# A change to a kernel

A Trainium2 kernel in raw Bass. Each change is traced through the code before it is run; then its result is given, and at the end why.

## The inputs

From the reference program:

~~~python
D_MODEL = 2048
BATCH = 1
SEQ = 256
DEPTH = 1
CHUNK = 64
Q_BLOCK = 128
PLE_DIM = 256
FOX_HEADS = 8
FOX_HEAD_DIM = D_MODEL // 16
GLA_HEADS = 4
GLA_KEY_DIM = D_MODEL // 16
GLA_VAL_DIM = D_MODEL // 8
GLA_GATE_RANK = 16
GLA_GATE_TAU = 16.0
D_FF = ((8 * D_MODEL // 3 + 255) // 256) * 256
EPS = 1e-6
FOX_W = FOX_HEADS * FOX_HEAD_DIM
GLA_KW = GLA_HEADS * GLA_KEY_DIM
GLA_VW = GLA_HEADS * GLA_VAL_DIM
IN_SPLITS = (FOX_W, FOX_W, FOX_W, FOX_HEADS, GLA_KW, GLA_KW, GLA_VW, GLA_VW, GLA_GATE_RANK)
D_IN = sum(IN_SPLITS)
kernel_name = "hybrid_fox_gla_macaron_ple"
_drawn_inputs = setup_inputs
def setup_inputs(seed: int = 0) -> dict:
    key = jax.random.key(seed)
    ks = iter(jax.random.split(key, 32))
    f32 = jnp.float32
    def w(shape, fan_in):
        return jax.random.normal(next(ks), (DEPTH,) + shape, f32) * (fan_in ** -0.5)
    def gain(shape):
        return 1.0 + 0.05 * jax.random.normal(next(ks), shape, f32)
    def bias(shape, mean=0.0, std=0.01):
        return mean + std * jax.random.normal(next(ks), shape, f32)
    return {
        "x": jax.random.normal(next(ks), (BATCH, SEQ, D_MODEL), f32),
        "p": jax.random.normal(next(ks), (DEPTH, BATCH, SEQ, PLE_DIM), f32),
        "ffn1_norm": gain((DEPTH, D_MODEL)),
        "ffn1_w_gate": w((D_MODEL, D_FF), D_MODEL),
        "ffn1_w_up": w((D_MODEL, D_FF), D_MODEL),
        "ffn1_w_down": w((D_FF, D_MODEL), D_FF),
        "mix_norm": gain((DEPTH, D_MODEL)),
        "w_in": w((D_MODEL, D_IN), D_MODEL),
        "fox_forget_bias": bias((DEPTH, FOX_HEADS), mean=3.0, std=0.1),
        "gla_gate_up": w((GLA_GATE_RANK, GLA_KW), GLA_GATE_RANK),
        "gla_gate_bias": bias((DEPTH, GLA_KW)),
        "gla_head_norm": gain((DEPTH, GLA_VAL_DIM)),
        "w_branch_fox": w((FOX_W, D_MODEL), FOX_W),
        "w_branch_gla": w((GLA_VW, D_MODEL), GLA_VW),
        "w_merge_gate": w((D_MODEL, 2 * D_MODEL), D_MODEL),
        "b_merge_gate": bias((DEPTH, 2 * D_MODEL)),
        "w_out": w((D_MODEL, D_MODEL), D_MODEL),
        "ffn2_norm": gain((DEPTH, D_MODEL)),
        "ffn2_w_gate": w((D_MODEL, D_FF), D_MODEL),
        "ffn2_w_up": w((D_MODEL, D_FF), D_MODEL),
        "ffn2_w_down": w((D_FF, D_MODEL), D_FF),
        "ple_norm": gain((DEPTH, D_MODEL)),
        "w_ple_proj": w((PLE_DIM, D_MODEL), PLE_DIM),
        "w_ple_gate": w((D_MODEL, D_MODEL), D_MODEL),
        "final_norm": gain((D_MODEL,)),
    }
def setup_inputs(seed=0):
    import zlib
    import numpy as np
    out = dict(_drawn_inputs(seed))
    spreads = {}
    factors = {'fox_forget_bias': 43.144,
     'gla_gate_bias': 8.0,
     'gla_head_norm': 4.05,
     'b_merge_gate': 8.0,
     'ffn2_norm': 3.282,
     'ple_norm': 143.998}
    for name, (base, spread) in spreads.items():
        noise = np.random.default_rng([zlib.crc32(name.encode()), seed]).standard_normal(out[name].shape)
        drawn = base * np.exp(spread * noise) if base else spread * noise
        out[name] = __import__('jax').numpy.asarray(drawn.astype(out[name].dtype))
    for name, factor in factors.items():
        out[name] = (out[name] * factor).astype(out[name].dtype)
    return out
~~~

## The kernel

This version passes the check below. Parts that the changes do not touch are left out, as marked.

~~~python
from collections import namedtuple
from contextlib import ExitStack
import numpy as np
import concourse.bass as bass
from concourse import mybir
P = 128
F32 = mybir.dt.float32
F32R = mybir.dt.float32r
ALU = mybir.AluOpType
ACT = mybir.ActivationFunctionType
AX_X = mybir.AxisListType.X
TOK = 256
TT = TOK // P
D = 2048
KD = D // P
FF = 5632
PARTS = (4, 4, 3)
PLE = 256
HEADS = 8
DH = 128
GH = 4
DK = 128
# ... lines 23 to 25 left out
CHUNK = 64
EPS = 1e-6
COLS = 512
BK = 2
RING = 4
NEG = -3.0e38
FQ, FK, FV, GQ, GK, GV, GR = 0, 8, 16, 24, 28, 32, 40
SLABS = 48
# ... lines 34 to 41 left out
US, HS = 3, 3
QUADS = 4
TALL = 5
HID = 16
FULL = 2
# ... lines 47 to 49 left out
def ffn_pairs():
    pairs, j = [], 0
    for part, ups in enumerate(PARTS):
        kt0 = 4 * sum(PARTS[:part])
# ... lines 54 to 57 left out
PAIR = ffn_pairs()
PAIRS = len(PAIR)
# ... lines 60 to 84 left out
    pair = PAIR[stage[0].pair]
# ... lines 86 to 88 left out
def padded(n):
    return -(-n // RING) * RING
PHASES = {
# ... lines 92 to 99 stand in the diff
    for name, (n, nb) in PHASES.items():
        block[name], group[name] = b, g
        b += n * nb if nb else padded(ffn_items(name)) + (FIRST_BLOCKS if name == "ffn1" else 0)
        g += n
    turn, t = {}, 0
    for name, n in TURNS.items():
        turn[name] = t
# ... lines 107 to 109 left out
def ring_order(stage_of_item, size, first):
    count = len(stage_of_item)
    skips = (size - 1 - first - (count - 1)) % size
    skip_at = [stage_of_item.index(i) for i in SKIP_STAGES[:skips]]
    order, at = [], first
# ... lines 115 to 121 left out
    counts, steps, stages, after = {"raw": [0] * TALL, "trio": [0] * US}, 0, {}, {}
    for name, first in FIRST.items():
# ... lines 124 to 130 left out
        slot, at, made, trio_of = 0, b0, [], {}
# ... lines 132 to 159 left out
        after[block[NEXT_OF[name]]] = (raw_free[0:2], split_after)
    return stages, after
def build(nc, x, x_turned, all_gains, p, ffn1_up, ffn1_w_down, w_in,
# ... lines 163 to 165 left out
    BLOCK, GROUP, TURN, END = starts()
# ... lines 167 to 174 left out
        first = blk - blk % RING
        return AFTER[first][1][blk % RING // 2] if first in AFTER else blk - RING + 1
    ADDED = {}
    for name, first in FIRST.items():
# ... lines 179 to 181 left out
    ROWS = {"down1": GROUP["ffn1"] + 2 * (PAIRS - 2), "out": GROUP["out"], "down2": GROUP["ffn2"] + 2 * (PAIRS - 2)}
# ... lines 183 to 187 left out
        first = (US + sum(down_shared(part) for part in range(len(PARTS)))) * (name == "ffn2")
# ... lines 189 to 191 left out
    with ExitStack() as ctx:
        def sb(name, shape, dt=F32):
            return ctx.enter_context(nc.sbuf_tensor(name, shape, dt))
        def shared(*views):
            size, made = 0, []
            for name, shape, dt in views:
                with nc.sbuf_tensor(name, shape, dt) as made_one:
# ... lines 199 to 210 left out
        x_hi, x_lo = x_both[:, 0:KD, :], x_both[:, KD:, :]
        slab_r, slab = shared(("slab_r", [P, SLABS, TOK], F32R), ("slab", [P, SLABS, TT, P], F32))
        gates, y_r, more1, more1_r = shared(("gates", [P, 8, TT, COLS], F32), ("y_r", [P, 2 * KD, TOK], F32R),
                                            ("more1", [P, 16, COLS], F32), ("more1_r", [P, 16, COLS], F32R))
# ... lines 215 to 219 left out
        scratch = sb("scratch", [P, TT, COLS])
        ident = sb("ident", [P, P])
# ... lines 222 to 224 left out
        gains = sb("gains", [P, 4 * KD + 2])
# ... lines 226 to 237 left out
        qk_t = in_room(1024, 2 * TOK)
# ... lines 239 to 272 left out
        hid_full = slab[:, 2 * HID + 4 * HS:2 * HID + 4 * HS + 4, :, :].rearrange("p (u a) b c -> p u a (b c)", u=FULL)
# ... lines 274 to 279 left out
        thin_flat = gates[:, 6, :, :].rearrange("p t c -> p (t c)")
        thin_raw = thin_flat[:, 0:KD * THIN].rearrange("p (k c) -> p k c", k=KD)
        thin_w = y_r[:, 0:8, :].rearrange("p a (b c) -> p (a b) c", c=P)
        gate_up = gates[0:RANK + 1, 5, 0, :]
        down_t = gates[0:32, 5, 1, 0:TOK]
        embedding = ple_room[:, 0:4, :, :]
# ... lines 286 to 295 stand in the diff
        trio_full = [sem(f"trio_full{i}") for i in range(US)]
        steps_made, parts_copied, combined = sem("steps_made"), sem("parts_copied"), sem("combined")
        half_done = sem("half_done")
# ... lines 299 to 303 left out
        read_out = sem("read_out")
        turned = sem("turned")
        turned_hi = sem("turned_hi")
        turned_lo = sem("turned_lo")
# ... lines 308 to 327 left out
        fox_turned, fox_qk, fox_biased, fox_scored = (sem(n) for n in ("fox_turned", "fox_qk", "fox_biased", "fox_scored"))
# ... lines 329 to 438 left out
        def _(pool):
# ... lines 440 to 522 left out
            pool.dma_start(p_tm, p[0, 0].rearrange("(t p) c -> p t c", p=P)).then_inc(tail_full, 16)
            pool.wait_ge(multiplied, BLOCK["ple"])
# ... lines 525 to 531 left out
        def _(act):
# ... lines 533 to 537 left out
            def split(blk, slot, full):
                act.wait_ge(raw_full[slot], 32 * full)
                if not isinstance(blk, int) or blk >= RING:
                    act.wait_ge(multiplied, split_after(blk) if isinstance(blk, int) else blk - RING + 1)
                nc.scalar.activation(w_hi[:, slot, :, :], raw[:, slot, :, :], ACT.Copy).then_inc(hi_split, 1)
            def splits(blk, j0, j1, full=None):
                for j in range(j0, j1):
                    if full is None:
# ... lines 546 to 561 stand in the diff
                if t == TT - 1:
                    made.then_inc(sumsq_done, 1)
            def square(c):
                for t in range(TT):
                    square_tile(c, t)
            def silu(after, name, pair):
                act.wait_ge(multiplied, after)
                banks = banks_of(name, pair)
                if UP_TURN[name] + 2 * PAIR[pair].n > TURNS["x"]:
                    act.wait_ge(turned, UP_TURN[name] + 2 * PAIR[pair].n - TURNS["x"])
                for ct in range(2):
                    for t in range(TT):
                        last = nc.scalar.activation(scratch[:, t, ct * TOK:(ct + 1) * TOK], banks[2 * ct + t][:, 0:TOK], ACT.Silu,
                                                    scale=rstd[:, t:t + 1])
# ... lines 576 to 588 left out
            def copy_parts(name, pair):
# ... lines 590 to 593 left out
                banks = banks_of(name, pair)
# ... lines 595 to 597 left out
                nc.scalar.activation(m5_copy, banks[2][:, :], ACT.Copy).then_inc(parts_copied, 1)
            split_sums_so_far = [0]
            def split_sums(name, pair, u):
                n = sum_number(name, pair, u)
                act.wait_ge(sums_made, n + 1)
                nc.scalar.activation(sums_of(pair, u)[0], m1_copy.rearrange("p (s c) -> p s c", s=4), ACT.Copy).then_inc(sums_hi, 1)
                split_sums_so_far[0] = n + 1
            def turn_hidden(name, pair):
# ... lines 606 to 615 stand in the diff
                    for k, it in enumerate(stage):
                        split_item(name, it)
                        if k == 0 and shared_units(name, i):
                            copy_parts(name, i)
                        if k == 1 and i > 0 and PAIR[i - 1].kind == "up":
# ... lines 621 to 631 left out
                        if i + 1 in LAST_UP and k == sum_made_at(i) + 4 and shared_units(name, i + 2) == HS:
                            split_sums(name, i + 2, 1)
                        if i in LAST_UP and k == 3:
# ... lines 635 to 641 stand in the diff
            def turn_rows(name, c, hi, gain):
                act.wait_ge(read_out, ROWS[name] + c + 1)
# ... lines 644 to 650 stand in the diff
                    made.then_inc(turned_hi, 1)
                return made
            act.dma_start(x_t[:, 0:BK, :], x_turned[:, 0:BK, :]).then_inc(x_t_full[0], 16)
            act.dma_start(gains[:], all_gains).then_inc(gains_full, 16)
            act.wait_ge(warm_ready, 1)
            nc.scalar.activation(row_inv[:, 0:1], warm[:, 0:1], ACT.Copy)
            b = BLOCK["ffn1"]
            act.wait_ge(first_raw, 16)
            nc.scalar.activation(w_hi[:, 0, 0, :], raw[:, 0, 0, :], ACT.Copy).then_inc(first_hi, 1)
# ... lines 660 to 663 left out
            nc.scalar.activation(w_hi[:, 0, 1, :], raw[:, 0, 1, :], ACT.Copy).then_inc(hi_split, 1)
# ... lines 665 to 683 left out
            def project_out(after, bank, slab0, func=ACT.Copy):
                act.wait_ge(multiplied, after)
                for t in range(TT):
                    last = nc.scalar.activation(slab[:, bass.ds(slab0, 4), t, :],
                                                acc[bank + t][:, :].rearrange("p (s c) -> p s c", s=4),
                                                func, scale=rstd[:, t:t + 1])
# ... lines 690 to 708 left out
            nc.scalar.activation(thin_w[:, :, THIN_FOX:THIN_FOX + HEADS], thin_raw[:, :, 0:HEADS], ACT.Copy).then_inc(thin_hi_done, 1)
# ... lines 710 to 716 left out
            nc.scalar.activation(thin_rows[:], fox_bank[0][:, 0:TOK], ACT.Copy).then_inc(thin_copied, 1)
# ... lines 718 to 727 left out
            nc.scalar.activation(thin_rows[0:HEADS, :], fox_bank[0][0:HEADS, 0:TOK], ACT.Copy, scale=-1.0).then_inc(cum_copied, 1)
# ... lines 729 to 739 left out
            for t in range(TT):
                nc.scalar.activation(scratch[:, t, :], fox_bank[t][:, :], ACT.Exp, scale=1.0 / TAU)
            nc.scalar.activation(decay[:], turn_bank[0][:, 0:4 * GH], ACT.Exp, scale=1.0 / TAU).then_inc(suffix_exp, 1)
            splits(start, 7, 8)
            def fox_qk_copy(head):
                act.wait_ge(fox_turned, head + 1)
                nc.scalar.activation(qk_t[:, 0:TOK], fox_bank[0][:, 0:TOK], ACT.Copy, scale=DH ** -0.5)
                nc.scalar.activation(qk_t[:, TOK:], fox_bank[0][:, TOK:], ACT.Copy).then_inc(fox_qk, 1)
            def fox_exponentials(head):
                act.wait_ge(fox_max, head + 1)
                for n, sl in enumerate((slice(0, P), slice(P, 3 * P))):
                    last = nc.scalar.activation(probs[:, sl], probs[:, sl], ACT.Exp, bias=neg_max[:, n:n + 1],
                                                accum_out=row_sum[:, n:n + 1])
                last.then_inc(fox_exp, 1)
            def fox_probs_copy(head):
                act.wait_ge(fox_probs_turned, head + 1)
                nc.scalar.activation(probs_t[:], fox_bank[0][:, 0:3 * P], ACT.Copy).then_inc(fox_probs_t, 1)
            def fox_result(head):
                act.wait_ge(fox_mixed, head + 1)
                nc.scalar.activation(slab_r[:, FQ + head, :], fox_bank[1][:, 0:TOK], ACT.Copy).then_inc(fox_y_hi, 1)
            def gla_queries(pair):
                act.wait_ge(gla_q_turned, pair + 1)
                nc.scalar.activation(gq_t[:], turn_bank[0][:, :].rearrange("p (h c) -> p h c", h=2), ACT.Copy,
                                     scale=DK ** -0.5).then_inc(gla_q_ready, 1)
# ... lines 764 to 769 left out
            def gla_result(n):
# ... lines 771 to 773 left out
                for d in range(2):
                    s = GR + 4 * pair + d
                    last = nc.scalar.activation(slab_r[:, s:s + 3:2, t * P:(t + 1) * P], turned_y[:, :, d, :], ACT.Copy,
                                                scale=gains[:, 4 * KD + d:4 * KD + d + 1])
# ... lines 778 to 799 left out
                fox_exponentials(g)
            def gate_sigmoid(n):
                nc.scalar.activation(gates[:, n, :, :], gates[:, n, :, :], ACT.Sigmoid).then_inc(sigmoid_done, 1)
# ... lines 803 to 809 stand in the diff
                splits(start, 0, 2)
                if c == 0:
# ... lines 812 to 814 left out
                if c == 0:
                    fox_result(7)
                    act.wait_ge(read_out, GROUP["merge"] + 8)
# ... lines 818 to 841 left out
            def ple_gate(c):
                _, _, first, banks = next(x for x in PLE_GROUPS if x[:2] == ("G", c))
# ... lines 844 to 846 left out
                for t in range(TT):
                    nc.scalar.activation(scratch[:, t, :], ple_banks[banks][t][:, :], ACT.Sigmoid,
                                         scale=rstd[:, t:t + 1]).then_inc(sigmoid_done, 1)
            def ple_embedding(c):
                _, _, first, banks = next(x for x in PLE_GROUPS if x[:2] == ("E", c))
# ... lines 852 to 890 left out
            for t in range(TT):
                act.wait_ge(last_gate, t + 1)
                nc.scalar.activation(scratch[:, t, :], ple_banks[PLE_GROUPS[-1][3]][t][:, :], ACT.Sigmoid,
                                     scale=rstd[:, t:t + 1]).then_inc(sigmoid_done, 1)
# ... lines 895 to 902 left out
            act.dma_start(out_tm[:, 1, 0:COLS], h[:, 1, 0:COLS]).then_inc(stored, 16)
            act.wait_ge(out_ready_dve, 3 * TT)
            act.dma_start(out_tm[:, 1, COLS:2 * COLS], h[:, 1, COLS:2 * COLS]).then_inc(stored, 16)
        @block.vector
        def _(dve):
# ... lines 908 to 912 left out
            def split(blk, slot):
                dve.wait_ge(hi_split, blk + 1)
                nc.vector.tensor_tensor(w_lo[:, slot, :, :], raw[:, slot, :, :], w_hi[:, slot, :, :].bitcast(F32),
                                        ALU.subtract).then_inc(lo_split, 1)
# ... lines 917 to 934 stand in the diff
                nc.vector.tensor_scalar(meansq[:], meansq[:], 1.0 / D, EPS, ALU.mult, ALU.add).then_inc(meansq_done, 1)
            silus = [0]
            def hidden_out(name, pair):
                banks = banks_of(name, pair)
                for ct in range(2):
                    silus[0] += 1
                    dve.wait_ge(silu_done, silus[0])
                    for t in range(TT):
                        part = scratch[:, t, ct * TOK:(ct + 1) * TOK]
                        last = nc.vector.scalar_tensor_tensor(out=part, in0=banks[2 * ct + t][:, TOK:], scalar=rstd[:, t:t + 1],
                                                              in1=part, op0=ALU.mult, op1=ALU.mult)
                    last.then_inc(read_out, 1)
            def turn_hidden(name, pair):
# ... lines 948 to 956 stand in the diff
                for of, to in zip(raw_parts(name, it), lo_parts(name, it)):
                    n = of.shape[1]
                    last = nc.vector.tensor_tensor(to, of, hi_quad(name, it.quad)[:, at:at + n, :].bitcast(F32), ALU.subtract)
                    at += n
                last.then_inc(lo_split, item_counts(name, it))
            def make_steps(name, it):
# ... lines 963 to 970 left out
                nc.vector.tensor_tensor(t4, w21, q[:, 3, :], ALU.subtract).then_inc(steps_made, 1)
# ... lines 972 to 980 left out
            def make_sums(name, pair, u, hi=None, lo=None):
                if last_added[0] > 0:
                    dve.wait_ge(combined, last_added[0])
                if PAIR[pair].kind == "down":
                    first_up = sum(PARTS[:PAIR[pair].part])
                    dve.wait_ge(turned_lo, UP_TURN[name] + 2 * first_up + u + 1)
# ... lines 987 to 991 left out
                to = m1_copy.rearrange("p (s c) -> p s c", s=4)
# ... lines 993 to 996 left out
                nc.vector.tensor_tensor(to[:, 3, :], a12, to[:, 1, :], ALU.subtract).then_inc(sums_made, 1)
                dve.wait_ge(sums_made, sum_number(name, pair, u) + 1)
            def split_sums(name, pair, u):
# ... lines 1000 to 1002 left out
                nc.vector.tensor_tensor(to_lo, m1_copy.rearrange("p (s c) -> p s c", s=4), to_hi.bitcast(F32),
                                        ALU.subtract).then_inc(sums_lo, 1)
                dve.wait_ge(sums_lo, n + 1)
            def add_rows(c, banks, factor):
                for t in range(TT):
                    rows = h[:, t, COLS * c:COLS * (c + 1)]
                    last = nc.vector.scalar_tensor_tensor(out=rows, in0=banks[t][:, :], scalar=factor,
                                                          in1=rows, op0=ALU.mult, op1=ALU.add)
                last.then_inc(read_out, 1)
            def rows_out(c, after, factor):
                dve.wait_ge(multiplied, after)
# ... lines 1014 to 1020 stand in the diff
                    for k, it in enumerate(stage):
                        if k + 1 < len(stage) and stage[k + 1].kind == "A" and not steps_early(stage, k + 1):
# ... lines 1023 to 1050 left out
                        if i in LAST_UP and k == 2:
                            u = shared_units(name, i + 1) - 1
                            make_sums(name, i + 1, u, slab_r[:, 0:HID, :], slab_r[:, HID:2 * HID, :])
                        if i + 1 in LAST_UP and k == sum_made_at(i) + 4 and shared_units(name, i + 2) == HS:
                            split_sums(name, i + 2, 1)
                        if i in LAST_UP and k == 3:
# ... lines 1057 to 1063 stand in the diff
                dve.wait_ge(half_done, 1 if name == "ffn1" else 2)
                add_rows(2, banks_of(name, PAIRS - 1)[0:2], 0.5)
            def x_part(kt):
                return nc.vector.scalar_tensor_tensor(out=x_lo[:, kt, :], in0=x_t[:, kt, :], scalar=gains[:, kt:kt + 1],
                                                      in1=x_hi[:, kt, :].bitcast(F32), op0=ALU.mult, op1=ALU.subtract)
# ... lines 1069 to 1078 left out
            dve.wait_ge(turned_hi, 1)
            x_part(1).then_inc(turned_lo, 1)
            for j in range(1, FIRST_BLOCKS):
                if j % 2 == 0:
                    unit = j // 2
                    dve.wait_ge(turned_hi, unit + 1)
                    x_part(BK * unit)
                    x_part(BK * unit + 1).then_inc(turned_lo, 1)
# ... lines 1087 to 1230 left out
            def branch_a_out(c, after):
# ... lines 1232 to 1235 left out
                last.then_inc(read_out, 1)
            def branch_b_out(c, after):
                dve.wait_ge(multiplied, after)
                dve.wait_ge(sigmoid_done, 2 * c + 2)
                for t in range(TT):
                    last = nc.vector.tensor_tensor(gates[:, 4 + c, t, :], acc[2 + t][:, :], gates[:, 4 + c, t, :], ALU.mult)
                after_own(last)
                nc.vector.tensor_tensor(gates[:, c, :, :], gates[:, c, :, :], gates[:, 4 + c, :, :], ALU.add).then_inc(read_out, 1)
# ... lines 1244 to 1250 stand in the diff
                splits(start, 0, 2)
                if c == 0:
                    gla_mean(3)
# ... lines 1254 to 1290 left out
            def ple_out(c):
                dve.wait_ge(embedded, c + 1)
                columns = slice(COLS * c, COLS * (c + 1))
# ... lines 1294 to 1316 left out
            nc.vector.tensor_scalar(meansq[:], meansq[:], 1.0 / D, EPS, ALU.mult, ALU.add).then_inc(means_begun, 1)
            dve.wait_ge(means_begun, 1)
            for t in range(TT):
                rows = h[:, t, 3 * COLS:]
                dve.wait_ge(sigmoid_done, 8 + TT * 3 + t + 1)
                after_own(nc.vector.tensor_tensor(scratch[:, t, :], embedding[:, 3, t, :], scratch[:, t, :], ALU.mult))
                nc.vector.tensor_tensor(rows, rows, scratch[:, t, :], ALU.add).then_inc(final_rows, 1)
                dve.wait_ge(final_rows, t + 1)
                nc.vector.tensor_tensor(embedding[:, 3, t, :], rows, final_gain[:, 3 * COLS:], ALU.mult).then_inc(gained, 1)
# ... lines 1326 to 1328 left out
                for c in (2, 3, 1):
                    nc.vector.tensor_scalar(h[:, t, COLS * c:COLS * (c + 1)], embedding[:, c, t, :], rstd[:, t:t + 1],
                                            None, ALU.mult).then_inc(out_ready_dve, 1)
        @block.tensor
        def _(pe):
            def blocks(blk, bank, hi, lo, j0, j1, nb, slot0=None, tiles=None, banks=None):
                for j in range(j0, j1):
# ... lines 1336 to 1339 left out
                    for k in range(BK):
                        kt = BK * j + k
                        for t in range(TT):
                            tok = slice(t * P, (t + 1) * P)
                            to = (banks or acc[bank:bank + TT])[t][:, :]
                            nc.tensor.matmul(to, hi(kt)[:, tok], w_hi[:, slot, k, :], start=kt == 0, stop=False)
                            nc.tensor.matmul(to, hi(kt)[:, tok], w_lo[:, slot, k, :], start=False, stop=False)
                            last = nc.tensor.matmul(to, lo(kt)[:, tok], w_hi[:, slot, k, :], start=False,
                                                    stop=kt == BK * nb - 1)
                    last.then_inc(multiplied, 1)
            def bank_free(group):
# ... lines 1351 to 1377 stand in the diff
                nc.tensor.matmul(to, x, w_rest, start=False, stop=False, skip_group_check=primed)
                return nc.tensor.matmul(to, x_rest, w, start=False, stop=stop, skip_group_check=primed)
            def plain_part(name, it, ct, hi, lo, primed):
                banks, whole, rest = banks_of(name, it.pair), hi_quad(name, it.quad), lo_parts(name, it)[0]
                for k in range(BK):
                    for t in range(TT):
                        tok, kt = slice(t * P, (t + 1) * P), BK * it.unit + k
# ... lines 1385 to 1388 left out
            def shared_products(name, it, hi, lo):
                banks, whole = banks_of(name, it.pair), hi_quad(name, it.quad)
                rest = [part[:, n, :] for part in lo_parts(name, it) for n in range(part.shape[1])]
                first, second = BK * it.unit, BK * it.unit + 1
# ... lines 1393 to 1405 left out
            def tiles_of(first_turn):
                return lambda j: pe.wait_ge(turned_lo, first_turn + j + 1)
            hidden_of = of(slab_r, slab_r, 0, HID)
            def feed_forward(name, x_pair, first_rows=None, p_turn=False):
                down_turn = "down" + name[-1]
                for n, stage in enumerate(STAGES[name]):
# ... lines 1412 to 1416 left out
                    for k, it in enumerate(stage):
                        operand = x_pair if PAIR[it.pair].kind == "up" else hidden_of
                        pe.wait_ge(lo_split, it.at + 1)
                        if it.kind == "A":
                            if it.unit == 0 and i > 0:
                                pe.wait_ge(read_out, GROUP[name] + 2 * i)
                                if hidden_turned:
                                    pe.wait_ge(turned_lo, hidden_turned)
# ... lines 1425 to 1428 left out
                        if it.kind == "S":
                            if PAIR[i].kind == "down" and hidden_turned and it.unit >= PAIR[i].units - 2:
                                pe.wait_ge(turned_lo, hidden_turned)
# ... lines 1432 to 1440 left out
                            for ct in range(2):
                                if name == "ffn2" and n == 0 and k == 0:
                                    pe.wait_ge(read_out, GROUP[name] - 1 + ct)
                                if name == "ffn2" and n == 0 and ct == 0:
                                    pe.wait_ge(turned_lo, TURN["out"] + it.unit + 1)
# ... lines 1446 to 1450 left out
                            turn_hidden(name, i - 1)
                        if i == PAIRS - 1 and k == 1:
# ... lines 1453 to 1459 stand in the diff
                turn_rows(down_turn, 2)
            x_of = of(x_hi, x_lo)
            def first_tiles(kt, hi, w):
                for t in range(TT):
                    made = nc.tensor.matmul(acc[t][:, :], hi[:, kt, t * P:(t + 1) * P], w[:, 0, kt, :],
                                            start=kt == 0 and hi is x_hi and w is w_hi, stop=False)
# ... lines 1466 to 1476 left out
            pe.wait_ge(turned_hi, 1)
# ... lines 1478 to 1480 left out
            pe.wait_ge(turned_lo, 1)
            first_tiles(1, x_lo, w_hi).then_inc(multiplied, 1)
            for j in range(1, FIRST_BLOCKS):
                unit, ct = j // 2, j % 2
                pe.wait_ge(turned_lo, unit + 1)
                pe.wait_ge(lo_split, j + 1)
                for k in range(BK):
                    for t in range(TT):
                        tok, kt = slice(t * P, (t + 1) * P), BK * unit + k
# ... lines 1490 to 1495 left out
            def after_rows(name, phase, hi_lo):
                start = BLOCK[phase]
                tiles = tiles_of(TURN[name])
# ... lines 1499 to 1518 left out
            for t in range(TT):
                to, rows = fox_bank[1][:, t * P:t * P + P // 2], thin_rows[:, t * P:(t + 1) * P]
# ... lines 1521 to 1541 left out
            nc.tensor.matmul(sums[:, P:TOK], log_f[:, 1, :], up_to[:], start=False, stop=True).then_inc(cum_mult, 1)
# ... lines 1543 to 1557 left out
            def fox_turn(head):
                if head > 0:
                    pe.wait_ge(fox_probs_t, head)
                else:
                    pe.wait_ge(suffix_exp, 1)
                    pe.wait_ge(read_out, GROUP["project"] + 10)
                for n, s in enumerate((FQ + head, FK + head)):
                    for t in range(TT):
                        at = n * TOK + t * P
                        last = nc.tensor.transpose(fox_bank[0][:, at:at + P], slab[:, s, t, :], ident[:])
                last.then_inc(fox_turned, 1)
            def fox_scores(head):
                pe.wait_ge(fox_qk, head + 1)
                if head > 0:
                    pe.wait_ge(fox_y_lo, head)
                s0, s1 = fox_bank[1][:, 0:P], fox_bank[1][:, P:3 * P]
                nc.tensor.matmul(s0, qk_t[:, 0:P], qk_t[:, TOK:TOK + P], start=True, stop=True)
                nc.tensor.matmul(s1, qk_t[:, P:TOK], qk_t[:, TOK:], start=True, stop=True).then_inc(fox_scored, 1)
# ... lines 1576 to 1595 left out
            def gla_products(n):
# ... lines 1597 to 1603 left out
                for hh in range(2):
                    hd = 2 * pair + hh
                    for half in range(2):
                        rows = slice(half * CHUNK, (half + 1) * CHUNK)
# ... lines 1608 to 1610 left out
            def gla_read_states(n):
                t = n % 2
                pe.wait_ge(gla_state, 2 * n + 2)
                for hh in range(2):
                    for half in range(2):
                        rows = slice(half * CHUNK, (half + 1) * CHUNK)
# ... lines 1617 to 1630 left out
            for g in range(8):
                start, bank = b + 8 * g, 2 * (g % 2)
# ... lines 1633 to 1648 left out
                blocks(start, bank, *x_of, 6, 8, 8)
                fox_mix(g)
            b, g0 = BLOCK["branch"], GROUP["branch"]
            fox_of, gla_of = of(slab_r, slab_r, FQ, FK), of(slab_r, slab_r, GR, GV)
            def turn_merged(c):
# ... lines 1654 to 1660 stand in the diff
                tiles = (lambda j: pe.wait_ge(fox_y_lo, 2 * j + 2)) if c == 0 else None
                blocks(start, 0, *fox_of, 0, 2, 4, tiles=tiles)
                if c == 0:
                    gla_turn_result(3)
                blocks(start, 0, *fox_of, 2, 3, 4, tiles=tiles)
# ... lines 1666 to 1671 left out
                tiles = (lambda j: pe.wait_ge(gla_y_lo, 2 if j < 2 else 4)) if c == 0 else None
                blocks(start + 4, 2, *gla_of, 0, 4, 4, tiles=tiles)
            b, g0o = BLOCK["out"], GROUP["out"]
            for c in range(4):
                start, bank = b + 8 * c, 2 * (c % 2)
                bank_free(g0o + c)
                tiles = tiles_of(TURN["branch"]) if c == 0 else None
# ... lines 1679 to 1687 left out
            p_of = of(p_hi, p_lo)
            for kind, c, first, banks in PLE_GROUPS:
                start, at = BLOCK["ple"] + first, ple_banks[banks]
                if kind == "E":
# ... lines 1692 to 1704 stand in the diff
                    blocks(start, 0, *y_of, 0, 8 if c < 3 else 4, 8, tiles=tiles_of(TURN["down2"]) if c == 0 else None,
                           banks=at)
            for t in range(TT):
                tok = slice(t * P, (t + 1) * P)
# ... lines 1709 to 1721 left out
def laid_out(inputs):
# ... lines 1723 to 1727 left out
    half = COLS // 2
    for ffn in ("ffn1", "ffn2"):
        both = np.stack([given[f"{ffn}_w_gate"][0].reshape(UNITS, BK, P, -1, 2, half),
                         given[f"{ffn}_w_up"][0].reshape(UNITS, BK, P, -1, 2, half)], axis=5)
# ... lines 1732 to 1748 left out
~~~

## The check

Each version is built for the chip and then run in the instruction-level simulator with its race detector on. The run must end, and the outputs must be finite and agree with the reference within bounds. A version can fail by a data race, a semaphore race, a deadlock, NaN or inf, wrong values, a read of memory that it has not written, or a refusal by the build. The simulator fills memory that was never written with NaN and refuses most reads of bytes that still belong to an earlier tile.

## Change 1, to the kernel above

~~~diff
--- before.py
+++ after.py
@@ -92,8 +92,8 @@
     "ffn1": (2 * PAIRS, None), "project": (12, 8), "merge": (8, 8), "branch": (8, 4), "out": (4, 8),
     "ffn2": (2 * PAIRS, None), "ple": (4, 9),
 }
-PLE_GROUPS = (("E", 0, 0, "acc0"), ("E", 1, 1, "fox"), ("G", 0, 2, "acc2"), ("E", 2, 10, "fox"),
-              ("G", 1, 11, "acc0"), ("E", 3, 19, "fox"), ("G", 2, 20, "acc2"), ("G", 3, 28, "acc0"))
+PLE_GROUPS = (("E", 0, 0, "acc0"), ("E", 1, 1, "acc2"), ("G", 0, 2, "acc0"), ("E", 2, 10, "acc2"),
+              ("G", 1, 11, "fox"), ("E", 3, 19, "acc2"), ("G", 2, 20, "acc0"), ("G", 3, 28, "fox"))
 TURNS = {"x": 8, "up1": 22, "down1": 8, "branch": 8, "out": 8, "up2": 22, "p": 1, "down2": 8}
 def starts():
     block, group, b, g = {}, {}, 0, 0
@@ -286,10 +286,18 @@
         final_gain = ple_room[:, 4:6, :, :].rearrange("p g t c -> p (g t c)")
         p_tm = slab[:, 12:14, :, :].rearrange("p a b c -> p (a b c)").rearrange("p (t c) -> p t c", t=TT)
         p_hi, p_lo = slab_r[:, 14:16, :], slab_r[:, 28:30, :]
-        acc = [ctx.enter_context(nc.psum_tensor(f"acc{i}", [P, COLS], F32)) for i in range(4)]
-        turn_bank = [ctx.enter_context(nc.psum_tensor(f"turn{i}", [P, COLS], F32)) for i in range(2)]
-        fox_bank = [ctx.enter_context(nc.psum_tensor(f"fox{i}", [P, COLS], F32)) for i in range(2)]
+        x_set = ctx.enter_context(nc.psum_tensor("acc", [P, 4, COLS], F32))
+        y_set = ctx.enter_context(nc.psum_tensor("turn", [P, 4, COLS], F32))
+        acc = [x_set[:, i, :] for i in range(4)]
+        turn_bank, fox_bank = [y_set[:, i, :] for i in range(2)], [y_set[:, 2 + i, :] for i in range(2)]
         x_banks, y_banks = acc, [*turn_bank, *fox_bank]
+        HALF = P // 2
+        def in_halves(ap):
+            return ap.rearrange("p (n h c) -> p h n c", h=2, c=HALF)
+        def turned_halves(banks, first, count):
+            return banks[:, :, HALF * first:HALF * (first + count)].rearrange("p h (n c) -> p h n c", c=HALF)
+        def set_of(name, pair):
+            return x_set if banks_of(name, pair) is x_banks else y_set
         def banks_of(name, pair):
             return x_banks if pair % 2 == 0 else y_banks
         tall_full = [sem(f"tall_full{i}") for i in range(TALL)]
@@ -546,16 +554,15 @@
                         split(blk + j, (blk + j) % RING, filled(blk + j))
                     else:
                         split(blk + j, j % RING, full + j // RING)
-            def turn_gained(t, hi, kt, gain):
+            def turn_gained(t, n, hi, kt, gain):
                 act.wait_ge(turned, t + 1 - TURNS["x"])
                 for k in range(2):
-                    last = nc.scalar.activation(hi[:, kt + k, :], turn_bank[t % 2][:, k * TOK:(k + 1) * TOK],
+                    last = nc.scalar.activation(in_halves(hi[:, kt + k, :]), turned_halves(y_set[:, 2 * n:2 * n + 2, :], 2 * k, 2),
                                                 ACT.Copy, scale=gains[:, gain + kt + k:gain + kt + k + 1])
                 last.then_inc(turned_hi, 1)
-            def turn_plain(t, bank, out_ap):
+            def turn_plain(t, n, out_ap):
                 act.wait_ge(turned, t + 1 - TURNS["x"])
-                nc.scalar.activation(out_ap, turn_bank[bank][:, :].rearrange("p (k c) -> p k c", k=2), ACT.Copy)\
-                    .then_inc(turned_hi, 1)
+                nc.scalar.activation(in_halves(out_ap.rearrange("p k c -> p (k c)")), turned_halves(y_set[:, 2 * n:2 * n + 2, :], 0, 4), ACT.Copy).then_inc(turned_hi, 1)
             def square_tile(c, t):
                 made = nc.scalar.activation(scratch[:, t, :], h[:, t, COLS * c:COLS * (c + 1)], ACT.Square,
                                             accum_out=sumsq[:, t, c:c + 1])
@@ -606,10 +613,10 @@
                 for ct in range(2):
                     t = UP_TURN[name] + 2 * PAIR[pair].n + ct
                     act.wait_ge(turned, t + 1 - TURNS["x"])
-                    kt, bank = PAIR[pair].kt0 + 2 * ct, banks_of(name, pair)[2 * ct][:, :].rearrange("p (k c) -> p k c", k=2)
+                    kt, halves = PAIR[pair].kt0 + 2 * ct, turned_halves(set_of(name, pair)[:, 2 * ct:2 * ct + 2, :], 0, 4)
                     if kt < BK * FULL:
-                        nc.scalar.activation(hid_full[:, kt // BK, :, :], bank, ACT.Copy)
-                    nc.scalar.activation(slab_r[:, kt:kt + 2, :], bank, ACT.Copy).then_inc(turned_hi, 1)
+                        nc.scalar.activation(in_halves(hid_full[:, kt // BK, :, :].rearrange("p k c -> p (k c)")), halves, ACT.Copy)
+                    nc.scalar.activation(in_halves(slab_r[:, kt:kt + 2, :].rearrange("p k c -> p (k c)")), halves, ACT.Copy).then_inc(turned_hi, 1)
             def feed_forward(name, normed, hi, gain, rows=None, p_turn=False):
                 for n, stage in enumerate(STAGES[name]):
                     i = FIRST[name] + n
@@ -635,7 +642,7 @@
                             split_sums(name, i + 1, shared_units(name, i + 1) - 1)
                         if i == PAIRS - 1 and k == 3:
                             if p_turn:
-                                turn_plain(TURN["p"], TURN["p"] % 2, p_hi)
+                                turn_plain(TURN["p"], 0, p_hi)
                             turn_rows("down" + name[-1], 0, hi, gain)
                         if i == PAIRS - 1 and k == 5:
                             turn_rows("down" + name[-1], 1, hi, gain)
@@ -644,7 +651,7 @@
                 act.wait_ge(sumsq_done, 4 * {"down1": 1, "out": 2, "down2": 3}[name] + c)
                 square(c)
                 for k in range(2):
-                    turn_gained(TURN[name] + 2 * c + k, hi, 4 * c + 2 * k, gain)
+                    turn_gained(TURN[name] + 2 * c + k, k, hi, 4 * c + 2 * k, gain)
             def x_part(kt):
                 made = nc.scalar.activation(x_hi[:, kt, :], x_t[:, kt, :], ACT.Copy, scale=gains[:, kt:kt + 1])
                 if kt % BK == BK - 1:
@@ -803,7 +810,7 @@
             def turn_merged(c):
                 for k in range(2):
                     t = TURN["branch"] + 2 * c + k
-                    turn_plain(t, t % 2, x_hi[:, 4 * c + 2 * k:4 * c + 2 * k + 2, :])
+                    turn_plain(t, k, x_hi[:, 4 * c + 2 * k:4 * c + 2 * k + 2, :])
             b = BLOCK["branch"]
             for c in range(4):
                 start = b + 8 * c
@@ -917,18 +924,22 @@
             def splits(blk, j0, j1, slot0=None):
                 for j in range(j0, j1):
                     split(blk + j, (blk + j) % RING if slot0 is None else (slot0 + j) % RING)
-            def turn_gained(t, hi, lo, kt, gain):
+            def turn_gained(t, n, hi, lo, kt, gain):
                 dve.wait_ge(turned_hi, t + 1)
                 for k in range(2):
-                    last = nc.vector.scalar_tensor_tensor(
-                        out=lo[:, kt + k, :], in0=turn_bank[t % 2][:, k * TOK:(k + 1) * TOK],
-                        scalar=gains[:, gain + kt + k:gain + kt + k + 1], in1=hi[:, kt + k, :].bitcast(F32),
-                        op0=ALU.mult, op1=ALU.subtract)
+                    for tok in range(TT):
+                        tokens = slice(tok * P, (tok + 1) * P)
+                        last = nc.vector.scalar_tensor_tensor(
+                            out=lo[:, kt + k, tokens].rearrange("p (h c) -> p h c", h=2),
+                            in0=y_set[:, 2 * n:2 * n + 2, HALF * (2 * k + tok):HALF * (2 * k + tok + 1)],
+                            scalar=gains[:, gain + kt + k:gain + kt + k + 1],
+                            in1=hi[:, kt + k, tokens].bitcast(F32).rearrange("p (h c) -> p h c", h=2),
+                            op0=ALU.mult, op1=ALU.subtract)
                 last.then_inc(turned_lo, 1)
-            def turn_plain(t, bank, hi_ap, lo_ap):
+            def turn_plain(t, n, hi_ap, lo_ap):
                 dve.wait_ge(turned_hi, t + 1)
-                nc.vector.tensor_tensor(lo_ap, turn_bank[bank][:, :].rearrange("p (k c) -> p k c", k=2),
-                                        hi_ap.bitcast(F32), ALU.subtract).then_inc(turned_lo, 1)
+                nc.vector.tensor_tensor(in_halves(lo_ap.rearrange("p k c -> p (k c)")), turned_halves(y_set[:, 2 * n:2 * n + 2, :], 0, 4),
+                                        in_halves(hi_ap.bitcast(F32).rearrange("p k c -> p (k c)")), ALU.subtract).then_inc(turned_lo, 1)
             def mean_square(n):
                 dve.wait_ge(sumsq_done, 4 * n + 4)
                 after_own(nc.vector.tensor_reduce(meansq[:], sumsq[:], AX_X, ALU.add))
@@ -948,9 +959,10 @@
                 for ct in range(2):
                     t, kt = UP_TURN[name] + 2 * PAIR[pair].n + ct, PAIR[pair].kt0 + 2 * ct
                     dve.wait_ge(turned_hi, t + 1)
-                    nc.vector.tensor_tensor(slab_r[:, HID + kt:HID + kt + 2, :],
-                                            banks_of(name, pair)[2 * ct][:, :].rearrange("p (k c) -> p k c", k=2),
-                                            slab_r[:, kt:kt + 2, :].bitcast(F32), ALU.subtract).then_inc(turned_lo, 1)
+                    nc.vector.tensor_tensor(in_halves(slab_r[:, HID + kt:HID + kt + 2, :].rearrange("p k c -> p (k c)")),
+                                            turned_halves(set_of(name, pair)[:, 2 * ct:2 * ct + 2, :], 0, 4),
+                                            in_halves(slab_r[:, kt:kt + 2, :].bitcast(F32).rearrange("p k c -> p (k c)")),
+                                            ALU.subtract).then_inc(turned_lo, 1)
             def split_item(name, it):
                 dve.wait_ge(hi_split, it.at + 1)
                 at = 0
@@ -1014,7 +1026,7 @@
                 add_rows(c, acc[2 * (c % 2):2 * (c % 2) + 2], factor)
             def turn_rows(name, c, hi, lo, gain):
                 for k in range(2):
-                    turn_gained(TURN[name] + 2 * c + k, hi, lo, 4 * c + 2 * k, gain)
+                    turn_gained(TURN[name] + 2 * c + k, k, hi, lo, 4 * c + 2 * k, gain)
             def feed_forward(name, hi, lo, next_hi, next_lo, gain, first_rows=None, later_rows=None, p_turn=False):
                 for n, stage in enumerate(STAGES[name]):
                     i = FIRST[name] + n
@@ -1057,7 +1069,7 @@
                             split_sums(name, i + 1, shared_units(name, i + 1) - 1)
                         if i == PAIRS - 1 and k == 3:
                             if p_turn:
-                                turn_plain(TURN["p"], TURN["p"] % 2, p_hi, p_lo)
+                                turn_plain(TURN["p"], 0, p_hi, p_lo)
                             turn_rows("down" + name[-1], 0, next_hi, next_lo, gain)
                         if i == PAIRS - 1 and k == 5:
                             turn_rows("down" + name[-1], 1, next_hi, next_lo, gain)
@@ -1244,7 +1256,7 @@
             def turn_merged(c):
                 for k in range(2):
                     t, kt = TURN["branch"] + 2 * c + k, 4 * c + 2 * k
-                    turn_plain(t, t % 2, x_hi[:, kt:kt + 2, :], x_lo[:, kt:kt + 2, :])
+                    turn_plain(t, k, x_hi[:, kt:kt + 2, :], x_lo[:, kt:kt + 2, :])
             b = BLOCK["branch"]
             for c in range(4):
                 start = b + 8 * c
@@ -1351,27 +1363,31 @@
                 pe.wait_ge(read_out, group - 1)
             def of(hi_tensor, lo_tensor, hi0=0, lo0=0):
                 return (lambda kt: hi_tensor[:, hi0 + kt, :]), (lambda kt: lo_tensor[:, lo0 + kt, :])
-            def turn(t, bank, tile):
-                if not isinstance(t, int) or t >= 2:
-                    pe.wait_ge(turned_lo, t - 1)
+            def turn_tiles(banks, n, tile):
+                for tok in range(TT):
+                    for half in range(2):
+                        rows = slice(half * HALF, (half + 1) * HALF)
+                        last = nc.tensor.transpose(banks[:, half, HALF * (2 * n + tok):HALF * (2 * n + tok + 1)],
+                                                   tile(tok)[rows], ident[rows, rows])
+                return last
+            def turn(t, n, tile):
+                pe.wait_ge(turned_lo, t if t == TURN["down2"] else t - 1)
                 for k in range(2):
-                    for tok in range(TT):
-                        at = k * TOK + tok * P
-                        last = nc.tensor.transpose(turn_bank[bank][:, at:at + P], tile(k, tok), ident[:])
+                    last = turn_tiles(y_set[:, 2 * n:2 * n + 2, :], k, lambda tok: tile(k, tok))
                 last.then_inc(turned, 1)
             def turn_rows(name, c):
                 pe.wait_ge(read_out, ROWS[name] + c + 1)
                 for n in range(2):
                     t = TURN[name] + 2 * c + n
-                    turn(t, t % 2, lambda k, tok: h[:, tok, (4 * c + 2 * n + k) * P:(4 * c + 2 * n + k + 1) * P])
+                    if name != "out" and c == 0 and n == 1:
+                        pe.wait_ge(read_out, ROWS[name] + 2)
+                    turn(t, n, lambda k, tok: h[:, tok, (4 * c + 2 * n + k) * P:(4 * c + 2 * n + k + 1) * P])
             def turn_hidden(name, pair):
                 pe.wait_ge(read_out, GROUP[name] + 2 * pair + 2)
                 for ct in range(2):
                     for k in range(2):
-                        for tok in range(TT):
-                            at = k * TOK + tok * P
-                            last = nc.tensor.transpose(banks_of(name, pair)[2 * ct][:, at:at + P],
-                                                       scratch[:, tok, ct * TOK + k * P:ct * TOK + (k + 1) * P], ident[:])
+                        columns = slice(ct * TOK + k * P, ct * TOK + (k + 1) * P)
+                        last = turn_tiles(set_of(name, pair)[:, 2 * ct:2 * ct + 2, :], k, lambda tok: scratch[:, tok, columns])
                     last.then_inc(turned, 1)
             def product(to, x, x_rest, w, w_rest, start, stop, primed):
                 nc.tensor.matmul(to, x, w, start=start, stop=False, skip_group_check=primed)
@@ -1453,7 +1469,7 @@
                             if p_turn:
                                 pe.wait_ge(read_out, ROWS[down_turn] + 1)
                                 pe.wait_ge(tail_full, 16)
-                                turn(TURN["p"], TURN["p"] % 2, lambda k, tok: p_tm[:, tok, k * P:(k + 1) * P])
+                                turn(TURN["p"], 0, lambda k, tok: p_tm[:, tok, k * P:(k + 1) * P])
                             turn_rows(down_turn, 0)
                         if i == PAIRS - 1 and k == 3:
                             turn_rows(down_turn, 1)
@@ -1654,7 +1670,7 @@
                 pe.wait_ge(read_out, g0 + 2 * c + 2)
                 for n in range(2):
                     t = TURN["branch"] + 2 * c + n
-                    turn(t, t % 2, lambda k, tok: gates[:, c, tok, (2 * n + k) * P:(2 * n + k + 1) * P])
+                    turn(t, n, lambda k, tok: gates[:, c, tok, (2 * n + k) * P:(2 * n + k + 1) * P])
             for c in range(4):
                 start = b + 8 * c
                 bank_free(g0 + 2 * c)
@@ -1692,13 +1708,15 @@
                     if c == 0:
                         pe.wait_ge(turned_lo, TURN["p"] + 1)
                         bank_free(GROUP["ple"])
-                    elif c > 1:
+                    elif c == 1:
+                        pe.wait_ge(read_out, GROUP["ple"])
+                    else:
                         pe.wait_ge(embedded, c)
                     blocks(start, 0, *p_of, 0, 1, 1, banks=at)
                     if c == 1:
                         turn_rows("down2", 3)
                 else:
-                    if c == 1:
+                    if c == 0:
                         pe.wait_ge(embedded, 1)
                     if c > 1:
                         pe.wait_ge(sigmoid_done, 8 + TT * (c - 1))
~~~

### Trace

1. Hunks in order.
- `PLE_GROUPS`: E1–E3 move to acc2, G0 and G2 to acc0, G1 and G3 to fox.
- PSUM: eight one-bank tensors become `x_set` and `y_set`, each [128,4,512] fp32. `turn_bank` is y0,y1 and `fox_bank` is y2,y3. New helpers: `in_halves`, `turned_halves`, `set_of`.
- ACT and DVE `turn_gained`, `turn_plain`, `turn_hidden`: each reads a bank pair, `y_set[:,2n:2n+2]` or `set_of(...)[:,2ct:2ct+2]`. Callers pass n=k, and n=0 for the p turn.
- PE `turn_tiles`: 64-row transposes. `turn` has a new wait value, `turn_rows` has one new `read_out` wait, and `turn_hidden` writes all four banks of its set.
- PE PLE loop: E1 waits on `read_out`; the `embedded>=1` wait moves from G1 to G0.

2. Space and layout. Two tensors of 8192 B per partition total 16 KiB, the same eight banks. `turn_tiles` writes bank `half`, columns 64(2k+tok)..+64. k=0,tok=0 gives 0–63 and k=1,tok=1 gives 192–255. `turned_halves(.,0,4)` reads [p,h,n,c] with n=2k+tok. `in_halves` on (k c), 512 wide, puts an element at 128n+64h+c = 256k+128tok+64h+c, which is the token position. For `turn_gained`, first=2k and count=2 give columns 128k..128k+128 against a 256-wide row with n=tok. The DVE form reads [p,2,64] at 64(2k+tok). Every column read has been written by a transpose of the same turn, and the indices agree.

3. Operand legality. The input `tile(tok)[64:128]` and `ident[64:128,64:128]` start on the same partition, and the output is [128,64] from partition 0. The Trainium skill (PSUM) says different row tiles must not write one bank at once. Here half 0 always goes to the even bank and half 1 to the odd bank, so the two row tiles stay apart. The h step on PSUM is 512 elements inside a 2048-element row, so it stays on the partition. Each DVE instruction has one PSUM input.

4. Turn numbers. From `TURNS`: x 0, up1 8, down1 30, branch 38, out 46, up2 54, p 76, down2 77–84. An n=0 turn now takes y0,y1 and an n=1 turn takes y2,y3. For down1, t=30 (n=0), 31 (n=1), 32 (n=0): `turned_lo>=t-1` means turn t−2 has been read by DVE, and t−2 has the same n. Branch and out start at even t and behave the same way. Turn 76 uses n=0 and turn 77 uses n=0 again; `t if t == TURN["down2"]` waits for 77, so turn 76 is read first. Turn 78 (n=1) waits 77, turn 79 (n=0) waits 78, which covers turn 77, and turn 84 waits 83, which covers turn 82. DVE waits `turned_hi>=t+1` before reading, so ACT and DVE do not read one pair together.

5. Do the n=1 turns collide with FFN accumulators in y2,y3? `ROWS` places rows 0 and 1 on pair PAIRS−2 and rows 2 and 3 on pair PAIRS−1. The p turn waits `read_out>=ROWS+1` before it writes the turn banks, which fits pair PAIRS−2 sitting in `y_banks` with row group 0 in y0,y1 and row group 1 in y2,y3. The new `pe.wait_ge(read_out, ROWS[name] + 2)` before c=0,n=1 covers the read of y2,y3. For "out", DVE reads `acc[...]` only, so no such wait is needed. `PAIRS` is `len(PAIR)`, and the lines that fill that list are left out.

6. `turn_hidden` now overwrites banks 1 and 3 as well. It waits `read_out>=GROUP+2*pair+2`, so both `hidden_out` increments are in. Each increment follows the `silu_done` wait and both t reads on DVE. The next A item on that set waits `turned_lo>=hidden_turned`, whose definition is left out. The waits printed for S items alone are conditional, with lines 1432–1440 left out; the turn counts that covered banks 0 and 2 now also cover banks 1 and 3.

7. Fox banks around the mixer. `fox_bank` is written in the project phase (thin rows) after `turn_rows("down1",3)`, whose t=37 now holds y2,y3. The project's first group runs `tiles_of(TURN[name])`, waiting `turned_lo>=30+j+1`, up to 38 at j=7. This covers turn 37 before later PE work. In branch, `turn_merged(c)` n=1 writes y2,y3 after c=0's `tiles` waits reach `fox_y_lo>=8` at j=3, the last read of the fox result. GLA uses of the banks are in lines left out.

8. PLE on PE, in order.
- E0 on acc0 has unchanged waits.
- E1 on acc2 (acc[2:4] by its name) waits `read_out>=GROUP["ple"]`. `ROWS["down2"]` = GROUP["ple"]−4, so this is row group 3, the last DVE read of pair PAIRS−1. It is the same value that `turn_rows("down2",3)` waits for next.
- Turns 83 and 84 write y0,y1 and y2,y3.
- G0 on acc0 waits `embedded>=1`, so E0 is copied out. Its tiles wait up to `turned_lo>=85`, so turn 84 is read.
- E2 on acc2 waits `embedded>=2`, so E1 is copied.
- G1 on fox has no wait of its own. The last users of y2,y3 are turn 84's ACT and DVE reads, closed by G0's wait for 85 on the same sequencer.
- E3 on acc2 waits `embedded>=3`, so E2 is copied.
- G2 on acc0 waits `sigmoid_done>=8+2=10`, both G0 sigmoids.
- G3 on fox waits `sigmoid_done>=12`, both G1 sigmoids.

ACT looks its banks up from `PLE_GROUPS`, including `PLE_GROUPS[-1][3]`, so readers follow the move.

9. Can G0's earlier `embedded>=1` deadlock? ACT's `ple_embedding(0)` needs only E0's block, unless ACT places it behind something that needs G0. PE previously waited `embedded>=2` at E2, directly after G0. Weight splits for G0 blocks on ACT need `multiplied>=blk-3`, and block ple+5 needs ple+2, so embedding 0 would have to come before that split. ACT's order is in lines 852–890, left out, and the printed lines show no cycle.

10. Semaphore counts. `turned`, `turned_hi` and `turned_lo` still rise by one per turn, each from one engine. The increment stays on the last instruction: PE transposes complete in program order by the Trainium skill (TensorE). The four DVE writes to `lo` and the ACT writes to `hi` go to disjoint bytes, so no same-engine hazard is added. Transposes from a half-array tile that follow full-array matmuls on the same bank are each preceded by a wait on that bank's reader.

11. Weighing. No printed line shows a fault. The riskiest new access is turn 78 and turn 31 writing y2,y3 over the FFN accumulator, closed by `pe.wait_ge(read_out, ROWS[name] + 2)`. Next is G1 writing the fox banks, closed by G0's `turned_lo` wait for 85. The remaining risk lies in left-out lines: ACT's PLE order, S-item waits and GLA bank use, where a race would be the likeliest failure. The forecast is a pass.

Verdict before the run: it passes the check (chance of passing: 66 in 100).

### Result

The version passed the check. It also gave the right result on a Trainium2 chip.

## Why change 1 passed

A near version failed with a data race:

~~~text
PsumBankConflict: PSUM bank conflict (core 0): PE WRITE(acc) and the earlier PE WRITE(acc) both use PSUM bank 0, partitions 0-31, and nothing orders them: the earlier instruction is PE instruction #270 and engine PE is only synchronized with PE instructions through #197. PSUM collision: two Tensor Engine matmuls from different row tiles (stationary operands at SBUF partitions 0 and 64, tiling mode 64x128) write the same PSUM bank quadrant (partitions 0-127 and 0-127) without ordering. The PE array runs different row tiles of one tiling mode concurrently; on trn2 this is NRT error 1004 (PSUM_COLLISION) at 4 or more fp32 columns per matmul and silently wrong sums at 1-2 columns.
[cut]
~~~

From that version to this one (the hunks that bear on the fault; 10 others are left out):

~~~diff
--- before.py
+++ after.py
@@ -293,8 +293,8 @@
         x_banks, y_banks = acc, [*turn_bank, *fox_bank]
         HALF = P // 2
-        def by_token_tile(ap):
-            return ap.rearrange("p k (t c) -> p k t c", t=TT)
-        def turned_tiles(banks, first, count):
-            return banks[:, :, P * first:P * (first + count)].rearrange("p t (k c) -> p k t c", k=count)
+        def in_halves(ap):
+            return ap.rearrange("p (n h c) -> p h n c", h=2, c=HALF)
+        def turned_halves(banks, first, count):
+            return banks[:, :, HALF * first:HALF * (first + count)].rearrange("p h (n c) -> p h n c", c=HALF)
         def set_of(name, pair):
             return x_set if banks_of(name, pair) is x_banks else y_set
@@ -1362,16 +1365,14 @@
                 return (lambda kt: hi_tensor[:, hi0 + kt, :]), (lambda kt: lo_tensor[:, lo0 + kt, :])
             def turn_tiles(banks, n, tile):
-                for upper in range(2):
-                    for tok in range(TT):
-                        half = upper ^ tok
+                for tok in range(TT):
+                    for half in range(2):
                         rows = slice(half * HALF, (half + 1) * HALF)
-                        to = banks[:, tok, P * n + HALF * half:P * n + HALF * (half + 1)]
-                        last = nc.tensor.transpose(to, tile(tok)[rows], ident[rows, rows])
+                        last = nc.tensor.transpose(banks[:, half, HALF * (2 * n + tok):HALF * (2 * n + tok + 1)],
+                                                   tile(tok)[rows], ident[rows, rows])
                 return last
             def turn(t, n, tile):
-                if n == 0:
-                    pe.wait_ge(turned_lo, t)
+                pe.wait_ge(turned_lo, t if t == TURN["down2"] else t - 1)
                 for k in range(2):
-                    last = turn_tiles(y_set[:, 0:2, :], 2 * n + k, lambda tok: tile(k, tok))
+                    last = turn_tiles(y_set[:, 2 * n:2 * n + 2, :], k, lambda tok: tile(k, tok))
                 last.then_inc(turned, 1)
             def turn_rows(name, c):
@@ -1385,5 +1388,5 @@
                     for k in range(2):
                         columns = slice(ct * TOK + k * P, ct * TOK + (k + 1) * P)
-                        last = turn_tiles(set_of(name, pair)[:, 0:2, :], 2 * ct + k, lambda tok: scratch[:, tok, columns])
+                        last = turn_tiles(set_of(name, pair)[:, 2 * ct:2 * ct + 2, :], k, lambda tok: scratch[:, tok, columns])
                     last.then_inc(turned, 1)
             def product(to, x, x_rest, w, w_rest, start, stop, primed):
~~~

The easiest place to break was the new 64-row transposes. The Trainium skill (PSUM) states the rule, and the message repeats it: TensorE writes from different row tiles of one tiling mode must not reach one bank and quadrant unordered.

The near version chose the bank by token tile, `to = banks[:, tok, ...]`, with `half = upper ^ tok`. One call wrote half 0 to bank 0, half 1 to bank 1, half 1 to bank 0, half 0 to bank 1, with no wait between them. Bank 0 thus took rows 0–63 and rows 64–127, the message's "SBUF partitions 0 and 64", in disjoint columns. The message names `acc`, bank 0, so the pair is likely two transposes of `turn_hidden` on `set_of(name, pair)[:, 0:2, :]` for an even pair.

This version chooses the bank by half: `banks[:, half, HALF * (2 * n + tok):...]`. Each pair handed in starts at bank 0 or 2 of its set, so rows 0–63 write even banks and rows 64–127 odd banks. `in_halves` and `turned_halves` restore token order for the readers. The original kernel transposed all 128 rows at once with `ident[:]`, so these turns had no second row tile. The chip also gave the right result.

The trace in hindsight. Step 3 decided it; step 11 ranked other accesses as riskier than this one.

Step 4: "t−2 has the same n" fails for t=30 and 31; turns 28 and 29 are `turn_hidden` turns (up1 spans 8–29).

Step 9: "block ple+5 needs ple+2, so embedding 0 would have to come before that split" is one short. That count is met by E0 and E1; under `blk - RING + 1` the first split needing G0 is ple+6.

Steps 5, 6, 7, 9 and the last sentence of step 10 rested on left-out lines. The pass settles ACT's PLE order, the S-item waits and GLA bank use for this run.

To carry over. When a full 128-row transpose or matmul is split into row tiles, list the PSUM bank that each tile writes, in issue order. No bank and quadrant may receive two different row tiles of one tiling mode without a wait or an explicit drain between them, and disjoint columns do not make it safe.
